# A change to a kernel

A Trainium2 kernel in Tile for eight cores. Each change is traced through the code before it is run; then its result is given, and at the end why.

## The inputs

From the reference program:

~~~python
D_MODEL = 2048
BATCH = 1
SEQ = 256
DEPTH = 2
N_EVEN = (DEPTH + 1) // 2
N_ODD = DEPTH // 2
EPS = 1e-6
D_FF = 4 * D_MODEL
GROUP_DIM = 128
D_A = D_MODEL // 2
D_B = D_MODEL - D_A
N_A_GROUPS = D_A // GROUP_DIM
CHUNK = 128
CONV_WIDTH = 31
D_AB_IN = 2 * D_A + 2 * D_B
N_HEADS = 16
Q_RANK = 512
KV_RANK = 512
NOPE_DIM = 128
ROPE_DIM = 64
V_DIM = 128
QK_DIM = NOPE_DIM + ROPE_DIM
D_MLA_IN = Q_RANK + KV_RANK + ROPE_DIM
ROPE_THETA = 10000.0
Q_BLOCK = 128
ATTN_SCALE = QK_DIM ** -0.5
kernel_name = "hybrid_sgu_conv_mla_adaln_trunk"
_drawn_inputs = setup_float32
def setup_float32(seed: int = 0) -> dict:
    key = jax.random.key(0)
    ks = jax.random.split(key, 32)
    f = jnp.float32
    nrm = lambda k, shp, sc: jax.random.normal(k, shp, f) * sc
    d = D_MODEL
    return {
        "x": nrm(ks[0], (BATCH, SEQ, d), 1.0),
        "c": nrm(ks[1], (BATCH, d), 1.0),
        "norm1_g": 1.0 + nrm(ks[2], (DEPTH, d), 0.02),
        "norm2_g": 1.0 + nrm(ks[3], (DEPTH, d), 0.02),
        "ada_w": nrm(ks[4], (DEPTH, d, 6 * d), 0.5 * d ** -0.5),
        "ada_b": nrm(ks[5], (DEPTH, 6 * d), 0.01),
        "mlp_w1": nrm(ks[6], (DEPTH, d, D_FF), d ** -0.5),
        "mlp_w2": nrm(ks[7], (DEPTH, D_FF, d), D_FF ** -0.5),
        "ab_w_in": nrm(ks[8], (N_EVEN, d, D_AB_IN), d ** -0.5),
        "sgu_norm_g": 1.0 + nrm(ks[9], (N_EVEN, N_A_GROUPS, GROUP_DIM), 0.02),
        "sgu_w": nrm(ks[10], (N_EVEN, N_A_GROUPS, CHUNK, CHUNK), CHUNK ** -0.5),
        "sgu_b": 1.0 + nrm(ks[11], (N_EVEN, N_A_GROUPS, CHUNK), 0.02),
        "conv_w": nrm(ks[12], (N_EVEN, CONV_WIDTH, D_B), CONV_WIDTH ** -0.5),
        "conv_b": nrm(ks[13], (N_EVEN, D_B), 0.01),
        "conv_ln_g": 1.0 + nrm(ks[14], (N_EVEN, D_B), 0.02),
        "conv_ln_b": nrm(ks[15], (N_EVEN, D_B), 0.01),
        "ab_w_out": nrm(ks[16], (N_EVEN, D_A + D_B, d), (D_A + D_B) ** -0.5),
        "mla_w_in": nrm(ks[17], (N_ODD, d, D_MLA_IN), d ** -0.5),
        "mla_q_norm_g": 1.0 + nrm(ks[18], (N_ODD, Q_RANK), 0.02),
        "mla_kv_norm_g": 1.0 + nrm(ks[19], (N_ODD, KV_RANK), 0.02),
        "mla_w_uq": nrm(ks[20], (N_ODD, Q_RANK, N_HEADS * QK_DIM), Q_RANK ** -0.5),
        "mla_w_ukv": nrm(ks[21], (N_ODD, KV_RANK, N_HEADS * (NOPE_DIM + V_DIM)), KV_RANK ** -0.5),
        "mla_q_head_g": 1.0 + nrm(ks[22], (N_ODD, QK_DIM), 0.02),
        "mla_k_head_g": 1.0 + nrm(ks[23], (N_ODD, QK_DIM), 0.02),
        "mla_w_out": nrm(ks[24], (N_ODD, N_HEADS * V_DIM, d), (N_HEADS * V_DIM) ** -0.5),
    }
def setup_float32(seed=0):
    import zlib
    import numpy as np
    out = dict(_drawn_inputs(seed))
    spreads = {}
    factors = {'norm1_g': 8.0,
     'norm2_g': 4.595,
     'sgu_norm_g': 24.179,
     'sgu_b': 8.0,
     'conv_b': 64.0,
     'conv_ln_g': 64.0,
     'conv_ln_b': 64.0,
     'mla_q_norm_g': 30.126,
     'mla_kv_norm_g': 34.966,
     'mla_q_head_g': 31.25,
     'mla_k_head_g': 27.158}
    for name, (base, spread) in spreads.items():
        noise = np.random.default_rng([zlib.crc32(name.encode()), seed]).standard_normal(out[name].shape)
        drawn = base * np.exp(spread * noise) if base else spread * noise
        out[name] = __import__('jax').numpy.asarray(drawn.astype(out[name].dtype))
    for name, factor in factors.items():
        out[name] = (out[name] * factor).astype(out[name].dtype)
    return out
def setup_inputs():
    return {k: jnp.asarray(v).astype(jnp.bfloat16) for k, v in setup_float32(0).items()}
~~~

## The kernel

This version passes the check below. Parts that the changes do not touch are left out, as marked.

~~~python
import numpy as np
import concourse.bass as bass
from concourse import mybir
T = ("core_a", "core_b", "hbm")
G = [list(range(8))]
F32 = mybir.dt.float32
F16 = mybir.dt.float16
BF = mybir.dt.bfloat16
FR = mybir.dt.float32r
AF = mybir.ActivationFunctionType
OP = mybir.AluOpType
AX = mybir.AxisListType
# ... lines 13 to 18 stand in the diff
        "norm1_g": (None, T),
        "norm2_g": (None, T),
        "mlp_w1": (None, None, T),
        "mlp_w2": (None, T, None),
        "sgu_norm_g": (None, T, None),
        "sgu_w": (None, T, None, None),
        "sgu_b": (None, T, None),
        "conv_w": (None, None, T),
        "conv_b": (None, T),
        "conv_ln_g": (None, T),
        "conv_ln_b": (None, T),
        "mla_w_in": (None, T, None),
# ... lines 31 to 43 left out
def _body(tc, ins, outs, es):
    nc = tc.nc
    ins = {k: v[tuple(slice(None) for _ in v.shape)] for k, v in ins.items()}
    out = outs[0]
    dve, act, pool, pe, sp = nc.vector, nc.scalar, nc.gpsimd, nc.tensor, nc.sync
    cpool = es.enter_context(tc.sbuf_pool(name="const", bufs=1))
    wp = es.enter_context(tc.sbuf_pool(name="wts", bufs=1))
    ap_ = es.enter_context(tc.sbuf_pool(name="acts", bufs=2))
    psp = es.enter_context(tc.psum_pool(name="psp", bufs=8))
    def acc(shape):
        return psp.tile(shape, F32, name="acc", tag="ps")
    def sm(shape, dt=F32):
        return psp.tile(shape, dt, name="sm", tag="ps")
    wdmas = []
    depth = [4]
    def wload(dst, src):
        d = sp.dma_start(out=dst, in_=src)
# ... lines 61 to 65 left out
        wdmas.append(d)
    pid = sp.partition_id()
    pida = act.partition_id()
    cin = cpool.tile([128, 16], BF, name="cin")
    act.dma_start(out=cin[:], in_=ins["c"][0].rearrange("(p k) -> p k", k=16))
    xin = cpool.tile([128, 2, 256], BF, name="xin")
    act.dma_start(out=xin[:], in_=ins["x"][0].rearrange("(h t) f -> t h f", t=128))
    rowa = cpool.tile([32, 128], BF, name="rowa")
# ... lines 74 to 79 left out
    rowb = cpool.tile([35, 128], BF, name="rowb")
    rowc = cpool.tile([12, 128], BF, name="rowc")
    vc = cpool.tile([128, 13], F32, name="vc")
    sguw = cpool.tile([128, 128], BF, name="sguw")
    sgub = cpool.tile([128, 128], BF, name="sgub")
# ... lines 85 to 101 left out
    def small_loads_mla():
        pool.dma_start(out=rowc[0:4, :], in_=ins["mla_q_norm_g"][0].rearrange("(m p) -> m p", p=128))
        pool.dma_start(out=rowc[4:8, :], in_=ins["mla_kv_norm_g"][0].rearrange("(m p) -> m p", p=128))
        pool.dma_start(out=rowc[8:9, 0:64], in_=ins["mla_k_head_g"][:, 128:192])
        pool.dma_start(out=rowc[8:9, 64:128], in_=ins["mla_k_head_g"][:, 128:192])
        pool.dma_start(out=rowc[9:10, :], in_=ins["mla_q_head_g"][:, 0:128])
        pool.dma_start(out=rowc[10:11, :], in_=ins["mla_k_head_g"][:, 0:128])
        pool.dma_start(out=rowc[11:12, 0:64], in_=ins["mla_q_head_g"][:, 128:192])
        pool.dma_start(out=rowc[11:12, 64:128], in_=ins["mla_q_head_g"][:, 128:192])
# ... lines 111 to 113 left out
    def load_ada(l, c):
        t = wp.tile([128, 16, 256], BF, name="ada", tag="ada", bufs=4)
        for k in range(0, 16, 4):
            wload(t[:, k:k + 4, :], ada_src[l][:, k:k + 4, bass.ds(pid * 256 + c * 2048, 256)])
        return t
    diag2 = [wp.tile([128, 16, 128], BF, name="diag", tag="w2", bufs=8) for _ in range(2)]
    adat = {}
    for c in (1, 0):
        adat[0, c] = load_ada(0, c)
    abin = {}
    absrc = ins["ab_w_in"][0].rearrange("(k p) (c f) -> p k c f", p=128, c=4)
    for c in (1, 0):
        for k in range(0, 16, 4):
            if k % 8 == 0:
                t = wp.tile([128, 8, 2, 128], BF, name="abin", tag="abin", bufs=4)
# ... lines 129 to 133 left out
    adat[0, 2] = load_ada(0, 2)
    about = []
    for i in range(2):
        t = wp.tile([128, 2048], BF, name="about", tag="about", bufs=2)
# ... lines 138 to 140 left out
        about.append(t)
    for c in (4, 3):
        adat[0, c] = load_ada(0, c)
    def load_w1(l):
        ts = []
        src = ins["mlp_w1"][l].rearrange("(k p) f -> p k f", p=128)
        for k in range(16):
            t = wp.tile([128, 1024], BF, name="w1", tag="w1", bufs=16)
            wload(t[:], src[:, k, :])
            ts.append(t)
        return ts
    def load_w2(l):
        ts = []
        src = ins["mlp_w2"][l].rearrange("(k p) f -> p k f", p=128)
        for k in range(8):
            t = wp.tile([128, 2048], BF, name="w2", tag="w2", bufs=8)
            for q in range(2):
                wload(t[:, q * 1024:(q + 1) * 1024], src[:, k, q * 1024:(q + 1) * 1024])
# ... lines 159 to 164 stand in the diff
    pool.memset(idb[:], 0.0)
    pool.affine_select(out=idb[:], in_=idb[:], compare_op=OP.not_equal, fill=1.0, base=0,
                       pattern=[[-1, 128]], channel_multiplier=1)
    pool.tensor_copy(out=id16[:], in_=idb[:])
    pool.tensor_copy(out=id32[:], in_=idb[:])
    ones32 = cpool.tile([128, 128], F32, name="ones32")
    dve.memset(ones32[:], 1.0)
    onesr = cpool.tile([128, 128], FR, name="onesr")
    dve.tensor_copy(out=onesr[:], in_=ones32[:])
    onesb = cpool.tile([128, 128], BF, name="onesb")
    dve.memset(onesb[:], 1.0)
    lnc = cpool.tile([128, 1], F32, name="lnc")
    dve.memset(lnc[:], 1.0 / 1024)
    o128 = cpool.tile([128, 128], BF, name="o128")
    dve.tensor_scalar(out=o128[:], in0=ones32[:], scalar1=1.0 / 128, scalar2=None, op0=OP.mult)
    o512 = cpool.tile([128, 128], BF, name="o512")
    dve.tensor_scalar(out=o512[:], in0=ones32[:], scalar1=1.0 / 512, scalar2=None, op0=OP.mult)
    ob64 = cpool.tile([128, 128], BF, name="ob64")
# ... lines 183 to 192 left out
    maskb = cpool.tile([128, 128], BF, name="maskb")
# ... lines 194 to 196 left out
    perm = cpool.tile([128, 128], FR, name="perm")
    for q in range(4):
        s = q ^ 1
        pool.tensor_copy(out=perm[:, q * 32:(q + 1) * 32], in_=id32[:, s * 32:(s + 1) * 32])
    act.preload_act_table_set("gelu_apprx_tanh_and_others")
    cth = cpool.tile([128, 16], F32, name="cth")
    act.activation(out=cth[:], in_=cin[:], func=AF.Tanh, scale=0.5)
# ... lines 204 to 206 left out
    cact = cpool.tile([128, 16], F16, name="cact")
    dve.scalar_tensor_tensor(out=cact[:], in0=cth[:], scalar=1.0, in1=ch[:], op0=OP.add, op1=OP.mult)
    vps = sm([128, 32], BF)
    pe.transpose(vps[:], rowa[:], idb[0:32, 0:32])
    va = cpool.tile([128, 32], F32, name="va")
    dve.tensor_copy(out=va[:], in_=vps[:])
    xT = []
    for h in range(2):
        ps = sm([128, 2, 128], BF)
        for j in range(2):
            pe.transpose(ps[:, j, :], xin[:, h, j * 128:(j + 1) * 128], idb[:])
        t = cpool.tile([128, 2, 128], F32, name=f"xT{h}")
        dve.tensor_copy(out=t[:], in_=ps[:])
        xT.append(t)
    def diag(k):
        return diag2[k // 16][:, k % 16, :]
    wst = cpool.tile([128, 128], BF, name="wst")
    vb = cpool.tile([128, 35], F32, name="vb")
    lnh = cpool.tile([128, 2], F32, name="lnh")
    def ab_consts():
        vps2 = sm([128, 35], BF)
        pe.transpose(vps2[:], rowb[:], idb[0:35, 0:35])
        dve.tensor_copy(out=vb[:], in_=vps2[:])
        wps = sm([128, 128], BF)
        pe.transpose(wps[:], sguw[:], idb[:])
        return wps
    def ab_diag(wps):
        for k in range(31):
            if k % 2 == 0:
                act.activation(out=diag(k), in_=idb[:], func=AF.Copy, scale=vb[:, k:k + 1])
            else:
                dve.tensor_scalar(out=diag(k), in0=idb[:], scalar1=vb[:, k:k + 1], scalar2=None, op0=OP.mult)
# ... lines 239 to 242 left out
    ybuf = cpool.tile([128, 30 + 256], F16, name="ybuf")
    dve.memset(ybuf[:, 0:30], 0.0)
    mod = [cpool.tile([128, 12], F32, name=f"mod{l}") for l in range(2)]
    der = [cpool.tile([128, 12], F32, name=f"der{l}") for l in range(2)]
    shc = [cpool.tile([128, 4], F16, name=f"shc{l}") for l in range(2)]
    def ada(l, c):
        wt = adat[l, c]
        ps = sm([128, 2])
        for j in range(2):
            for k in range(16):
                pe.matmul(ps[:, j:j + 1], lhsT=wt[:, k, j * 128:(j + 1) * 128], rhs=cact[:, k:k + 1],
                          start=(k == 0), stop=(k == 15))
        o = 8 + l * 12 + c * 2
        m = mod[l][:, c * 2:c * 2 + 2]
        dve.tensor_tensor(out=m, in0=ps[:], in1=va[:, o:o + 2], op=OP.add)
        if c in (1, 4):
            g = (0 if c == 1 else 4) + l * 2
            d = der[l][:, c * 2:c * 2 + 2]
            dve.scalar_tensor_tensor(out=d, in0=m, scalar=1.0, in1=va[:, g:g + 2], op0=OP.add, op1=OP.mult)
            dve.tensor_scalar(out=d, in0=d, scalar1=XS, scalar2=None, op0=OP.mult)
        elif c in (0, 3):
            q = 0 if c == 0 else 2
            dve.tensor_copy(out=shc[l][:, q:q + 2], in_=m)
        elif c == 5:
            dve.tensor_scalar(out=der[l][:, 10:12], in0=m, scalar1=64.0, scalar2=None, op0=OP.mult)
    def gs(l, n):
        return der[l][:, 2:4] if n == 1 else der[l][:, 8:10]
    def shf(l, n):
        return shc[l][:, 0:2] if n == 1 else shc[l][:, 2:4]
    def allgather(h, dst, src, pat):
        with tc.collective(replica_groups=G, shared_outs=[dst], sems=1, stream=f"s{h}") as cc:
            inc = cc.remote_dma_broadcast_einops(dst.bitcast(mybir.dt.uint16), src.bitcast(mybir.dt.uint16), remote_sem=cc.sems[0], repeat=pat)
            cc.wait_inc(cc.sems[0], inc, acquire=[dst])
    def alltoall(h, dst, src, pat):
        with tc.collective(replica_groups=G, shared_outs=[dst], sems=1, stream=f"s{h}") as cc:
            inc = cc.remote_dma_broadcast_einops(dst.bitcast(mybir.dt.uint16), src.bitcast(mybir.dt.uint16), remote_sem=cc.sems[0], rearrange=pat)
            cc.wait_inc(cc.sems[0], inc, acquire=[dst])
    pay = []
    for h in range(2):
        t = cpool.tile([128, 262], F16, name=f"pay{h}")
        dve.memset(t[:], 0.0)
        pay.append(t)
    def squares(h):
        sq = ap_.tile([128, 2, 128], BF, name="sq", tag="t5", bufs=9)
        act.activation(out=sq[:], in_=xT[h][:], func=AF.Square)
        return sq
    def stats(h):
        sq = squares(h)
        ps = sm([128, 1])
        for j in range(2):
            pe.matmul(ps[:], lhsT=sq[:, j, :], rhs=onesb[:, 0:1], start=(j == 0), stop=(j == 1))
        act.copy(out=pay[h][:, 260:262].bitcast(F32), in_=ps[:])
    def payload_shift(l, n):
        dve.tensor_copy(out=pay[0][:, 0:260].rearrange("p (j c) -> p j c", c=130)[:, :, 128:129],
                        in_=shf(l, n).unsqueeze(2))
    def payload(h, l, n):
        x = xT[h]
# ... lines 300 to 305 left out
    def gather_h(h):
        r = ap_.tile([128, 8, 262], F16, name="hg", tag="hg")
        allgather(h, r[:], pay[h][:], "R p f -> S p R f")
        return r
    def rstd_diag(r):
        st = ap_.tile([128, 4], F32, name="st", tag="st")
        dve.tensor_reduce(out=st[:, 0:1], in_=r[:, :, 260:262].bitcast(F32).rearrange("p r o -> p (r o)"),
                          axis=AX.X, op=OP.add)
        rs = rstd_col(st, 1.0 / 2048)
        dg = ap_.tile([128, 128], FR, name="dg", tag="t5", bufs=9)
        dve.tensor_scalar(out=dg[:], in0=id32[:], scalar1=rs, scalar2=1.0 / XS, op0=OP.mult, op1=OP.mult)
        return dg
    def rstd_bc(dg):
        ps = sm([128, 128])
        pe.matmul(ps[:], lhsT=onesr[:], rhs=dg[:], start=True, stop=True)
        rb = ap_.tile([128, 128], F32, name="rb", tag="rb")
        act.copy(out=rb[:], in_=ps[:])
        return rb
    def rstd_col(st, scale):
        dve.tensor_scalar(out=st[:, 1:2], in0=st[:, 0:1], scalar1=scale, scalar2=EPS, op0=OP.mult, op1=OP.add)
        pool.tensor_tensor(out=st[:, 2:3], in0=st[:, 1:2], in1=mhalf[:, 0:1], op=OP.pow)
        return st[:, 2:3]
    def bc(ap2, n, at=1):
        return ap2.unsqueeze(at).to_broadcast((ap2.shape[0], n, ap2.shape[1]) if at == 1 else (ap2.shape[0], ap2.shape[1], n))
    def kt(r, k):
        return r[:, k // 2, (k % 2) * 130:(k % 2) * 130 + 129]
    def out_proj(h, lhs, rhs, nk, kouter=False):
        y = ap_.tile([128, 16, 128], F16, name="yo", tag="yo")
        banks = {}
        order = [(b, k) for k in range(nk) for b in range(4)] if kouter else [(b, k) for b in range(4) for k in range(nk)]
        for b, k in order:
            if k == 0:
                banks[b] = acc([128, 4, 128])
            for d in range(4):
                dd = b * 4 + d
# ... lines 341 to 347 stand in the diff
            if b % 2 == 0:
                act.copy(out=y[:, b * 4:(b + 1) * 4, :], in_=banks[b][:])
            else:
                dve.tensor_copy(out=y[:, b * 4:(b + 1) * 4, :], in_=banks[b][:])
        r = ap_.tile([128, 8, 2, 128], F16, name="yr", tag="yr", bufs=3)
        alltoall(h, r[:], y[:], "R p (S j) t -> S p R j t")
        yr[h] = r
        yield
    yr = [None, None]
    def resid(h, r, gate):
        ps = sm([128, 2, 128])
        for R in range(8):
            pe.matmul(ps[:], lhsT=id16[:], rhs=r[:, R], start=(R == 0), stop=(R == 7))
        x = xT[h]
        for j in range(2):
            dve.scalar_tensor_tensor(out=x[:, j, :], in0=ps[:, j, :], scalar=gate[:, j:j + 1], in1=x[:, j, :],
                                     op0=OP.mult, op1=OP.add)
    ab = cpool.tile([128, 2, 2, 128], F16, name="ab")
# ... lines 366 to 372 left out
    def ab_mm(r, h, c):
        bk = acc([128, 2, 129])
        n = 129 if h == 0 else 128
        for k in range(16):
            for m in range(2):
                pe.matmul(bk[:, m, 0:n], lhsT=abin[c, k][:, m, :], rhs=kt(r, k)[:, 0:n],
                          start=(k == 0 and m == 0), stop=(k == 15 and m == 1))
        return bk
    def ab_evac(h, c, b, rb):
        if h == 0:
            act.copy(out=biasab[:, 2 * c:2 * c + 2], in_=b[:, :, 128])
            if c == 1:
                dve.tensor_scalar(out=hbias[:], in0=b[:, 1, 128:129], scalar1=0.5, scalar2=None, op0=OP.mult)
        t = ap_.tile([128, 2, 128], F32, name="abt", tag="t1k", bufs=6)
        dve.tensor_tensor(out=t[:], in0=b[:, :, 0:128], in1=bc(rb[:], 2), op=OP.mult)
        return t
    def ab_glu(h, t):
        sg = ap_.tile([128, 128], F32, name="sg", tag="t5", bufs=9)
        act.activation(out=sg[:], in_=t[:, 1, :], func=AF.Tanh, scale=0.5, bias=hbias[:])
        dve.tensor_scalar(out=sg[:], in0=sg[:], scalar1=0.5, scalar2=0.5, op0=OP.mult, op1=OP.add)
        dve.scalar_tensor_tensor(out=ybuf[:, 30 + h * 128:158 + h * 128], in0=t[:, 0, :], scalar=biasab[:, 2:3],
                                 in1=sg[:], op0=OP.add, op1=OP.mult)
    yc = cpool.tile([128, 2, 2, 128], F32, name="yc")
    def ab_conv(h):
        cps = sm([128, 128])
        for k in range(31):
            pe.matmul(cps[:], lhsT=diag(k), rhs=ybuf[:, h * 128 + k:h * 128 + k + 128], start=(k == 0), stop=(k == 30))
        act.activation(out=yc[:, 0, h], in_=cps[:], func=AF.Identity, bias=vb[:, 32:33])
        act.activation(out=yc[:, 1, h], in_=cps[:], func=AF.Square, bias=vb[:, 32:33])
    def ab_stats():
        sps = sm([128, 4])
# ... lines 404 to 406 left out
        sp_ = ap_.tile([128, 8], F16, name="lnp", tag="lnp")
        dve.tensor_tensor(out=sp_[:].bitcast(F32), in0=sps[:], in1=lneps[:], op=OP.add)
        lr = ap_.tile([128, 8, 8], F16, name="lnr", tag="lnr")
        allgather(0, lr[:], sp_[:], "R p f -> S p R f")
        return lr
    def ab_sgu(h, t):
        uv = ap_.tile([128, 2, 128], F16, name="uv", tag="t5", bufs=9)
        act.activation(out=uv[:, 1, :], in_=t[:, 1, :], func=AF.Gelu_apprx_tanh, bias=biasab[:, 1:2])
        yield
        vp = sm([128, 128], F16)
        pe.transpose(vp[:], uv[:, 1, :], id16[:])
        st = ap_.tile([128, 4], F32, name="st", tag="st")
        vsq = ap_.tile([128, 128], F32, name="vsq", tag="t5", bufs=9)
        act.activation(out=vsq[:], in_=vp[:], func=AF.Square, accum_out=st[:, 0:1])
        act.activation(out=uv[:, 0, :], in_=t[:, 0, :], func=AF.Gelu_apprx_tanh, bias=biasab[:, 0:1])
        rv = rstd_col(st, 1.0 / 128)
        yield
        vn = ap_.tile([128, 128], F16, name="vn", tag="t5", bufs=9)
        dve.tensor_scalar(out=vn[:], in0=vp[:], scalar1=rv, scalar2=None, op0=OP.mult)
        mp = sm([128, 128])
        pe.matmul(mp[:], lhsT=vn[:], rhs=wst[:], start=True, stop=True)
        yield
        mx = ap_.tile([128, 128], F32, name="mx", tag="t5", bufs=9)
        dve.scalar_tensor_tensor(out=mx[:], in0=mp[:], scalar=vb[:, 31:32], in1=sgub[:], op0=OP.mult, op1=OP.add)
        dve.tensor_tensor(out=ab[:, 0, h, :], in0=mx[:], in1=uv[:, 0, :], op=OP.mult)
        yield
    def ab_ln1(lr):
        s4 = ap_.tile([128, 4], F32, name="s4", tag="s4")
        dve.tensor_reduce(out=s4[:], in_=lr[:].bitcast(F32).rearrange("p r s -> p s r"), axis=AX.X, op=OP.add)
# ... lines 436 to 442 left out
    def ab_ln2(h, s4, v):
        dg = ap_.tile([128, 2, 128], FR, name="dg2", tag="t1k", bufs=6)
        dve.tensor_scalar(out=dg[:, 0, :], in0=id32[:], scalar1=v[:, 2 + h:3 + h], scalar2=None, op0=OP.mult)
        dve.tensor_scalar(out=dg[:, 1, :], in0=id32[:], scalar1=v[:, 2 + h:3 + h], scalar2=s4[:, h:h + 1],
                          op0=OP.mult, op1=OP.mult)
        ps = sm([128, 2, 128])
        pe.matmul(ps[:], lhsT=onesr[:], rhs=dg[:], start=True, stop=True)
        return ps
    def ab_ln3(h, ps):
        z = ap_.tile([128, 128], F32, name="z", tag="t5", bufs=9)
        dve.scalar_tensor_tensor(out=z[:], in0=yc[:, 0, h, :], scalar=lnh[:, 0:1], in1=ps[:, 0, :],
                                 op0=OP.mult, op1=OP.mult)
        z2 = ap_.tile([128, 128], F32, name="z2", tag="t5", bufs=9)
        dve.scalar_tensor_tensor(out=z2[:], in0=ps[:, 1, :], scalar=lnh[:, 0:1], in1=z[:],
                                 op0=OP.mult, op1=OP.subtract)
        th = ap_.tile([128, 128], F32, name="th", tag="t5", bufs=9)
        lt = act.activation(out=th[:], in_=z2[:], func=AF.Tanh, scale=-1.0, bias=lnh[:, 1:2])
        z3 = ap_.tile([128, 128], F32, name="z3", tag="t5", bufs=9)
        dve.tensor_scalar(out=z3[:], in0=z2[:], scalar1=-1.0, scalar2=lnh[:, 1:2], op0=OP.mult, op1=OP.add)
        return lt, th, z3
    def ab_ln4(h, th, z3):
# ... lines 464 to 507 stand in the diff
    W9 = 9 * 16
    PW = W9 + 32 + 10
    kT = cpool.tile([128, 2, 256], F16, name="kT")
    krz = cpool.tile([128, 2, 256], F16, name="krz")
    pool.memset(krz[:], 0.0)
    vt = cpool.tile([128, 2, 2, 128], F16, name="vt")
    mbias = cpool.tile([128, 10], F32, name="mbias")
    ln1 = []
    pls, crs = [None, None], [None, None]
    wqr = cpool.tile([128, 4, 128], BF, name="wqr")
    def mla_front(h):
        sq = squares(h)
        p = payload(h, 1, 1)
        yield
        n = 129 if h == 0 else 128
        banks = [acc([128, 3, n]) for _ in range(3)]
        pl = ap_.tile([128, 8, PW], F16, name="pl", tag="pl", bufs=1)
        for b in range(3):
            for q in range(3):
                m = b * 3 + q
                for j in range(2):
                    pe.matmul(banks[b][:, q, :], lhsT=win[j][:, m * 128:(m + 1) * 128],
                              rhs=p[:, j * 130:j * 130 + n], start=(j == 0), stop=(j == 1))
            o = pl[:, :, b * 48:(b + 1) * 48].rearrange("p s (m t) -> p s m t", t=16)
            i = banks[b][:, :, 0:128].rearrange("p m (s t) -> p s m t", t=16)
            (act.copy if b != 1 else dve.tensor_copy)(out=o, in_=i)
        sps = sm([128, 128])
        for j in range(2):
            pe.matmul(sps[:], lhsT=onesb[:], rhs=sq[:, j, :], start=(j == 0), stop=(j == 1))
        dve.tensor_copy(out=pl[:, :, W9:W9 + 32].bitcast(F32), in_=sps[:].rearrange("p (s t) -> p s t", t=16))
        if h == 0:
            for b in range(3):
                dve.tensor_copy(out=pl[:, :, W9 + 32 + b * 3:W9 + 35 + b * 3], in_=bc(banks[b][:, :, 128], 8))
            pool.memset(pl[:, :, PW - 1:PW], 0.0)
        else:
            pool.memset(pl[:, :, W9 + 32:PW], 0.0)
        r = ap_.tile([128, 8, PW], F16, name="plr", tag="yr", bufs=3)
        alltoall(h, r[:], pl[:], "R p S w -> S p R w")
        pls[h] = r
        yield
    def mla_mid(h):
        r = pls[h]
        ps = sm([128, PW])
        for R in range(8):
            pe.matmul(ps[:, 0:W9], lhsT=id16[:], rhs=r[:, R, 0:W9], start=(R == 0), stop=(R == 7))
        if h == 0:
            for R in range(8):
                pe.matmul(ps[:, W9 + 32:PW], lhsT=id16[:], rhs=r[:, R, W9 + 32:PW], start=(R == 0), stop=(R == 7))
        ms = ap_.tile([128, 16], F32, name="ms", tag="ms")
        dve.tensor_reduce(out=ms[:], in_=r[:, :, W9:W9 + 32].bitcast(F32).rearrange("p r t -> p t r"),
                          axis=AX.X, op=OP.add)
        ln1.append(act.activation(out=ms[:], in_=ms[:], func=AF.Ln, scale=1.0 / 2048, bias=epst))
        act.activation(out=ms[:], in_=ms[:], func=AF.Exp, scale=-0.5, bias=ln16[:])
        if h == 0:
            act.copy(out=mbias[:], in_=ps[:, W9 + 32:PW])
        yield
        c = ap_.tile([128, 9, 16], F32, name="c9", tag="c9")
        dve.tensor_tensor(out=c[:], in0=ps[:, 0:W9].rearrange("p (m t) -> p m t", t=16), in1=bc(ms[:], 9), op=OP.mult)
        dve.tensor_tensor(out=c[:], in0=c[:], in1=bc(mbias[:, 0:9], 16, at=2), op=OP.add)
        c2 = ap_.tile([128, 9, 16], BF, name="c92", tag="c92")
        act.activation(out=c2[:], in_=c[:], func=AF.Square)
        cg = ap_.tile([128, 9, 16], F32, name="cg", tag="cg")
        dve.tensor_tensor(out=cg[:], in0=c[:], in1=bc(vc[:, 0:9], 16, at=2), op=OP.mult)
        p2 = sm([128, 3, 16])
# ... lines 572 to 577 left out
        yield
        r2 = ap_.tile([128, 3, 16], F32, name="r2", tag="r2")
        act.activation(out=r2[:], in_=p2[:], func=AF.Ln, bias=epst)
        act.activation(out=r2[:], in_=r2[:], func=AF.Exp, scale=-0.5)
        cn = ap_.tile([128, 9, 16], F16, name="cn", tag="cn")
        kr = ap_.tile([128, 16], FR, name="kr", tag="kr")
        dve.tensor_tensor(out=kr[:], in0=cg[:, 8, :], in1=r2[:, 2, :], op=OP.mult)
        p3 = sm([128, 16])
        pe.matmul(p3[:], lhsT=perm[:], rhs=kr[:], start=True, stop=True)
        for g in range(2):
            dve.tensor_tensor(out=cn[:, 4 * g:4 * g + 4, :], in0=cg[:, 4 * g:4 * g + 4, :], in1=bc(r2[:, g, :], 4),
# ... lines 589 to 593 left out
        dve.tensor_tensor(out=cn[:, 8, :], in0=kr1[:], in1=kr2[:], op=OP.add)
        cr = ap_.tile([128, 8, 9, 16], F16, name="cr", tag="cr")
        allgather(h, cr[:].rearrange("p r m t -> p r (m t)"), cn[:].rearrange("p m t -> p (m t)"), "R p w -> S p R w")
        crs[h] = cr
        yield
    def mla_back(h):
        cr = crs[h]
        hs = slice(h * 128, (h + 1) * 128)
        nk = (h + 1) * 128
        nb = h + 1
        pk, pq, pv = acc([128, 2, 128]), acc([128, 3, 128]), acc([128, 2, 128])
        wq3 = [wuq[:, m, :].rearrange("p (e f) -> p e f", f=192) for m in range(4)]
# ... lines 606 to 609 left out
        sk = ap_.tile([128, 2, 128], BF, name="sk", tag="t1k", bufs=6)
        act.activation(out=sk[:], in_=pk[:], func=AF.Square)
        for m in range(4):
            pe.matmul(pq[:, 2, :], lhsT=wqr[:, m, :], rhs=cr[:, :, m, :], start=(m == 0), stop=(m == 3))
# ... lines 614 to 616 left out
        sq = ap_.tile([128, 3, 128], BF, name="sq3", tag="t15", bufs=2)
        act.activation(out=sq[:], in_=pq[:], func=AF.Square)
        q0 = ap_.tile([128, 128], FR, name="q0", tag="t5", bufs=9)
        dve.tensor_scalar(out=q0[:], in0=pq[:, 2, :], scalar1=vc[:, 11:12], scalar2=None, op0=OP.mult)
# ... lines 621 to 623 left out
        cT = ap_.tile([128, 4, 128], F16, name="cT", tag="cT")
        dve.tensor_copy(out=cT[:].rearrange("p m (r t) -> p m r t", t=16), in_=cr[:, :, 4:8, :].rearrange("p r m t -> p m r t"))
        nk_ = acc([128, 2, 128])
        pe.matmul(nk_[:], lhsT=o128[:], rhs=sk[:], start=True, stop=True)
        rk = ap_.tile([128, 2, 128], F32, name="rk", tag="t1k", bufs=6)
        act.activation(out=rk[:], in_=nk_[:], func=AF.Ln, bias=epst)
        act.activation(out=rk[:], in_=rk[:], func=AF.Exp, scale=-0.5)
        nq_ = acc([128, 3, 128])
        pe.matmul(nq_[:, 0:2, :], lhsT=o128[:], rhs=sq[:, 0:2, :], start=True, stop=True)
        pe.matmul(nq_[:, 2, :], lhsT=ob64[:], rhs=sq[:, 2, :], start=True, stop=True)
        pr_ = sm([128, 128])
        pe.matmul(pr_[:], lhsT=perm[:], rhs=q0[:], start=True, stop=True)
        for m in range(4):
            pe.matmul(pv[:], lhsT=cT[:, m, :], rhs=wk3[m][:, :, 128:256], start=(m == 0), stop=(m == 3))
        yield
        rq = ap_.tile([128, 3, 128], F32, name="rq", tag="t15", bufs=2)
        act.activation(out=rq[:], in_=nq_[:], func=AF.Ln, bias=epst)
        act.activation(out=rq[:], in_=rq[:], func=AF.Exp, scale=-0.5)
        q1 = ap_.tile([128, 128], F32, name="q1", tag="t5", bufs=9)
        dve.tensor_tensor(out=q1[:], in0=q0[:].bitcast(F32), in1=cos_t[:, hs], op=OP.mult)
        q2 = ap_.tile([128, 128], F32, name="q2", tag="t5", bufs=9)
        dve.tensor_tensor(out=q2[:], in0=pr_[:], in1=sin_t[:, hs], op=OP.mult)
        dve.tensor_tensor(out=q1[:], in0=q1[:], in1=q2[:], op=OP.add)
        dve.tensor_tensor(out=kT[:, :, hs], in0=pk[:], in1=rk[:], op=OP.mult)
        act.copy(out=vt[:, h, :, :], in_=pv[:])
        qT = ap_.tile([128, 3, 128], F16, name="qT", tag="t1k", bufs=6)
        dve.scalar_tensor_tensor(out=qT[:, 0:2, :], in0=pq[:, 0:2, :], scalar=vc[:, 12:13], in1=rq[:, 0:2, :],
                                 op0=OP.mult, op1=OP.mult)
        dve.tensor_tensor(out=qT[:, 2, :], in0=q1[:], in1=rq[:, 2, :], op=OP.mult)
        yield
        mxx = ap_.tile([128, 2], F32, name="mxx", tag="mxx")
        sums = ap_.tile([128, 2], F32, name="sme", tag="sme")
        pr = ap_.tile([128, 2, 256], F16, name="pr", tag="t1k", bufs=6)
        pT = ap_.tile([128, 2, 2, 128], F16, name="pT", tag="t1k", bufs=6)
        oT = ap_.tile([128, 2, 128], F16, name="oT", tag="t5", bufs=9)
        for e in range(2):
            sc = acc([128, nk])
            pe.matmul(sc[:], lhsT=qT[:, e, :], rhs=kT[:, e, 0:nk], start=True, stop=False)
            pe.matmul(sc[:], lhsT=qT[:, 2, :], rhs=krz[:, e, 0:nk], start=False, stop=False)
            pe.matmul(sc[:, h * 128:nk], lhsT=idb[:], rhs=maskb[:], start=False, stop=True)
            dve.tensor_reduce(out=mxx[:, e:e + 1], in_=sc[:], axis=AX.X, op=OP.max)
            dve.tensor_scalar(out=mxx[:, e:e + 1], in0=mxx[:, e:e + 1], scalar1=-SCALE, scalar2=None, op0=OP.mult)
            act.activation(out=pr[:, e, 0:nk], in_=sc[:], func=AF.Exp, scale=SCALE, bias=mxx[:, e:e + 1],
                           accum_out=sums[:, e:e + 1])
        yield
        tps = []
        for e in range(2):
            dve.reciprocal(out=sums[:, e:e + 1], in_=sums[:, e:e + 1])
            dr = ap_.tile([128, 128], F16, name="dr", tag="t5", bufs=9)
            dve.tensor_scalar(out=dr[:], in0=id16[:], scalar1=sums[:, e:e + 1], scalar2=None, op0=OP.mult)
            tp = sm([128, nb, 128])
# ... lines 675 to 680 stand in the diff
                pe.matmul(op_[:], lhsT=vt[:, b, e, :], rhs=pT[:, e, b, :], start=(b == 0), stop=(b == nb - 1))
            (act.copy if e == 0 else dve.tensor_copy)(out=oT[:, e, :], in_=op_[:])
# ... lines 683 to 697 stand in the diff
        stats(h)
        payload(h, l, n)
        rr[h] = gather_h(h)
    def step(g, n=1):
        for _ in range(n):
            next(g)
    def drain(g):
        for _ in g:
            pass
    E = mybir.EngineType
    es.enter_context(tc.manual_schedule(engines={E.PE, E.Activation, E.DVE}))
    for h in H:
        stats(h)
    wps = ab_consts()
    ada(0, 1)
    for h in H:
        payload(h, 0, 1)
    ada(0, 0)
    payload_shift(0, 1)
    for h in H:
        rr[h] = gather_h(h)
    ab_diag(wps)
    depth[0] = 4
    w2t = {0: load_w2(0)}
    adat[0, 5] = load_ada(0, 5)
    dg = rstd_diag(rr[0])
    bk0 = ab_mm(rr[0], 0, 1)
    rb0 = rstd_bc(dg)
    dg = rstd_diag(rr[1])
    ab_glu(0, ab_evac(0, 1, bk0, rb0))
    bk1 = ab_mm(rr[1], 1, 1)
    rb1 = rstd_bc(dg)
# ... lines 730 to 732 left out
    bk0 = ab_mm(rr[0], 0, 0)
# ... lines 734 to 736 left out
    step(g0)
    bk1 = ab_mm(rr[1], 1, 0)
    step(g0)
    g1 = ab_sgu(1, ab_evac(1, 0, bk1, rb1))
    s4, v4 = ab_ln1(lr)
    step(g1)
    step(g0)
    step(g1)
    ada(0, 2)
    lp0 = ab_ln2(0, s4, v4)
    step(g0)
    step(g1)
    lp1 = ab_ln2(1, s4, v4)
    lt0, th0, z0 = ab_ln3(0, lp0)
    step(g1)
    o0 = out_proj(0, lambda k: about[k], lambda k: ab[:, k, 0, :], 2, kouter=True)
    step(o0)
    ab_ln4(0, th0, z0)
    lt1, th1, z1 = ab_ln3(1, lp1)
    step(o0)
    ab_ln4(1, th1, z1)
    drain(o0)
    drain(out_proj(1, lambda k: about[k], lambda k: ab[:, k, 1, :], 2))
    for c in (4, 3):
        ada(0, c)
    payload_shift(0, 2)
    for h in H:
        resid(h, yr[h], mod[0][:, 4:6])
        next_h(h, 0, 2)
    small_loads_mla()
    for c in (1, 0):
        adat[1, c] = load_ada(1, c)
    win = []
    wsrc = ins["mla_w_in"][0].rearrange("(j p) f -> p j f", p=128)
    for j in range(2):
        t = wp.tile([128, 1152], BF, name="win", tag="abin", bufs=4)
        wload(t[:, 0:1088], wsrc[:, j])
        wload(t[:, 1088:1152], wsrc[:, j, 1024:1088])
        win.append(t)
    depth[0] = 3
    wukv = wp.tile([128, 4, 512], BF, name="wukv", tag="abin", bufs=4)
    wload(wukv[:], ins["mla_w_ukv"][0].rearrange("(m p) f -> p m f", p=128))
    wuq = wp.tile([128, 4, 384], BF, name="wuq", tag="abin", bufs=4)
    wload(wuq[:], ins["mla_w_uq"][0].rearrange("(m p) f -> p m f", p=128))
    wmo = []
    for i in range(2):
        t = wp.tile([128, 2048], BF, name="wmo", tag="about", bufs=2)
        for q in range(2):
            wload(t[:, q * 1024:(q + 1) * 1024], ins["mla_w_out"][0][i * 128:(i + 1) * 128, q * 1024:(q + 1) * 1024])
# ... lines 786 to 852 stand in the diff
~~~

## The check

Each version is built for the chip and then run in the instruction-level simulator with its race detector on. The run must end, and the outputs must be finite and agree with the reference within bounds. A version can fail by a data race, a semaphore race, a deadlock, NaN or inf, wrong values, a read of memory that it has not written, or a refusal by the build. The simulator fills memory that was never written with NaN and refuses most reads of bytes that still belong to an earlier tile. Tile gives a tile its slot at its first write; tiles of one tag take their slots in the order in which the code first writes them, while other ready work may be reordered; a deadlock over slots is found when the kernel is built.

## Change 1, to the kernel above

~~~diff
--- before.py
+++ after.py
@@ -13,6 +13,12 @@
 EPS = 1e-6
 XS = 1.0 / 16.0
 SCALE = 192 ** -0.5
+ORDER = """
+tab p p a05 vec a11 a10 sh1 r0 f0 f0 p p p i0 p p i0 p p late i0 wr
+r1 f1 f1 b0 b0 i1 b0 i1 a12 b0 b0 i1 b0 b0 b0 b0 b0 b0 a14 a13 sh2 b1 n0 b1 b1
+m0 m0 b1 d0 m0 m0 b1 m0 m0 b1 b1 b1 b1 b1 b1 m0 m0 n1 d1 m0 m0 m0 m0 m0 x0 x1
+m1 m1 m1 m1 m1 m1 m1 m1 m1 a15 gb q0 q0 q0 q0 q0 q0 q0 q0 q0 q1 q1 z0 q1 q1 z0 q1 q1 q1 q1 q1 z1 z1
+"""
 def input_shard_spec():
     return {
         "x": (None, None, T),
@@ -159,6 +165,12 @@
             ts.append(t)
         return ts
     w1t = {0: load_w1(0)}
+    wz = cpool.tile([128, 512], BF, name="wz")
+    dve.memset(wz[:], 0.0)
+    def warm(n):
+        ps = acc([128, 512])
+        for _ in range(n):
+            pe.matmul(ps[:], lhsT=idb[:], rhs=wz[:], start=True, stop=True)
     id16 = cpool.tile([128, 128], F16, name="id16")
     idb = cpool.tile([128, 128], BF, name="idb")
     id32 = cpool.tile([128, 128], F32, name="id32")
@@ -341,7 +353,7 @@
                 pe.matmul(banks[b][:, d, :], lhsT=lhs(k)[:, dd * 128:(dd + 1) * 128], rhs=rhs(k),
                           start=(k == 0 and d == 0), stop=(k == nk - 1 and d == 3))
             if k < nk - 1:
-                if kouter and b == 3:
+                if (kouter and b == 3) or (not kouter and nk == 8 and k == 3):
                     yield
                 continue
             yield
@@ -464,44 +476,111 @@
         dve.scalar_tensor_tensor(out=ab[:, 1, h, :], in0=th[:], scalar=1.0, in1=z3[:], op0=OP.add, op1=OP.mult)
     bias1 = [cpool.tile([128, 8], F32, name=f"bias1_{l}") for l in range(2)]
     aa = [None, None]
-    def mlp1(h, l, r, dg, kouter=False):
+    GR = {0: [(0, 3), (3, 6), (6, 8)], 1: [(0, 4), (4, 8)]}
+    def mlp1_mm(h, l, r, ps, m0, m1, k):
         n = 129 if h == 0 else 128
-        groups = [(0, 3), (3, 6), (6, 8)] if h == 0 else [(0, 4), (4, 8)]
-        ng = len(groups)
+        for m in range(m0, m1):
+            pe.matmul(ps[:, m - m0, :], lhsT=w1t[l][k][:, m * 128:(m + 1) * 128], rhs=kt(r, k)[:, 0:n],
+                      start=(k == 0 and m == m0), stop=(k == 15 and m == m1 - 1))
+    def mlp1_evac(h, l, a, rb, ps, m0, m1):
+        if h == 0:
+            dve.tensor_scalar(out=bias1[l][:, m0:m1], in0=ps[:, :, 128], scalar1=0.125, scalar2=None, op0=OP.mult)
+        t = ap_.tile([128, m1 - m0, 128], F32, name="mt", tag="t2k", bufs=2)
+        dve.tensor_tensor(out=t[:], in0=ps[:, :, 0:128], in1=bc(rb[:], m1 - m0), op=OP.mult)
+        u = ap_.tile([128, m1 - m0, 128], F16, name="mu_", tag="t1k", bufs=6)
+        for m in range(m0, m1):
+            act.activation(out=u[:, m - m0, :], in_=t[:, m - m0, :], func=AF.Relu, scale=0.125,
+                           bias=bias1[l][:, m:m + 1])
+        dve.tensor_tensor(out=a[:, m0:m1, :], in0=u[:], in1=u[:], op=OP.mult)
+    def mlp1(h, l, dg):
         a = ap_.tile([128, 8, 128], F16, name="a", tag="a")
         aa[h] = a
-        banks = [acc([128, m1 - m0, n]) for m0, m1 in groups]
-        order = [(k, g) for k in range(16) for g in range(ng)] if kouter else \
-                [(k, g) for g in range(ng) for k in range(16)]
+        n = 129 if h == 0 else 128
         rb = None
-        def evac(gi):
-            (m0, m1), ps = groups[gi], banks[gi]
-            if h == 0:
-                dve.tensor_scalar(out=bias1[l][:, m0:m1], in0=ps[:, :, 128], scalar1=0.125, scalar2=None, op0=OP.mult)
-            t = ap_.tile([128, m1 - m0, 128], F32, name="mt", tag="t2k", bufs=2)
-            dve.tensor_tensor(out=t[:], in0=ps[:, :, 0:128], in1=bc(rb[:], m1 - m0), op=OP.mult)
-            u = ap_.tile([128, m1 - m0, 128], F16, name="mu_", tag="t1k", bufs=6)
-            for m in range(m0, m1):
-                act.activation(out=u[:, m - m0, :], in_=t[:, m - m0, :], func=AF.Relu, scale=0.125,
-                               bias=bias1[l][:, m:m + 1])
-            dve.tensor_tensor(out=a[:, m0:m1, :], in0=u[:], in1=u[:], op=OP.mult)
-        for i, (k, g) in enumerate(order):
-            m0, m1 = groups[g]
-            for m in range(m0, m1):
-                pe.matmul(banks[g][:, m - m0, :], lhsT=w1t[l][k][:, m * 128:(m + 1) * 128], rhs=kt(r, k)[:, 0:n],
-                          start=(k == 0 and m == m0), stop=(k == 15 and m == m1 - 1))
-            if i == (len(order) * 3 // 8 if kouter else 12):
-                rb = rstd_bc(dg)
-            if not kouter and k == 15:
-                evac(g)
+        for g, (m0, m1) in enumerate(GR[h]):
+            ps = acc([128, m1 - m0, n])
+            for k in range(16):
+                mlp1_mm(h, l, rr[h], ps, m0, m1, k)
+                if g == 0 and k == 12:
+                    rb = rstd_bc(dg[h])
+                if k % 4 == 3 and k < 15:
+                    yield
+            yield
+            mlp1_evac(h, l, a, rb, ps, m0, m1)
+        yield
+    def mlp1_both(l, dg, lead=4):
+        banks = []
+        for h in range(2):
+            aa[h] = ap_.tile([128, 8, 128], F16, name="a", tag="a")
+            banks.append([acc([128, m1 - m0, 129 - h]) for m0, m1 in GR[h]])
+        rb = [None, None]
+        for i in range(16 + lead):
+            if i < 16:
+                for g, (m0, m1) in enumerate(GR[0]):
+                    mlp1_mm(0, l, rr[0], banks[0][g], m0, m1, i)
+                if i == 8:
+                    rb[0] = rstd_bc(dg[0])
+            if i == 16:
+                for g, (m0, m1) in enumerate(GR[0]):
+                    mlp1_evac(0, l, aa[0], rb[0], banks[0][g], m0, m1)
+            if i >= lead:
+                for g, (m0, m1) in enumerate(GR[1]):
+                    mlp1_mm(1, l, rr[1], banks[1][g], m0, m1, i - lead)
+                if i == 12:
+                    rb[1] = rstd_bc(dg[1])
+        for g, (m0, m1) in enumerate(GR[1]):
+            mlp1_evac(1, l, aa[1], rb[1], banks[1][g], m0, m1)
+    xtok, gateb = [], []
+    def final_prep(h):
+        ps = sm([128, 256])
+        for j in range(2):
+            pe.transpose(ps[:, j * 128:(j + 1) * 128], xT[h][:, j, :], id32[:])
+        t = ap_.tile([128, 256], F32, name="xtok", tag="t1k", bufs=6)
+        act.copy(out=t[:], in_=ps[:])
+        return t
+    def gate_prep():
+        dg = ap_.tile([128, 2, 128], FR, name="dg2", tag="t1k", bufs=6)
+        for j in range(2):
+            dve.tensor_scalar(out=dg[:, j, :], in0=id32[:], scalar1=der[1][:, 10 + j:11 + j], scalar2=None, op0=OP.mult)
+        ps = sm([128, 256])
+        pe.matmul(ps[:], lhsT=onesr[:], rhs=dg[:].rearrange("p j t -> p (j t)"), start=True, stop=True)
+        t = ap_.tile([128, 256], F32, name="gateb", tag="t1k", bufs=6)
+        act.copy(out=t[:], in_=ps[:])
+        gateb.append(t)
+    fin = [[None, None], [None, None]]
+    def mlp2_tok(h):
+        a = aa[h]
+        y = ap_.tile([128, 2, 8, 128], F16, name="yo", tag="yo")
+        wv = [w2t[1][k][:].rearrange("p (s j c) -> p s j c", s=8, j=2) for k in range(8)]
+        for j in range(2):
+            for q in range(2):
+                ps = acc([128, 4, 128])
+                for k in range(8):
+                    pe.matmul(ps[:], lhsT=a[:, k, :], rhs=wv[k][:, 4 * q:4 * q + 4, j, :], start=(k == 0), stop=(k == 7))
+                    if k == 3:
+                        yield
                 yield
-            elif kouter and g == ng - 1 and k % 4 == 3:
-                if k == 15:
-                    for gi in range(ng):
-                        evac(gi)
+                (act.copy if q == 0 else dve.tensor_copy)(out=y[:, j, 4 * q:4 * q + 4, :], in_=ps[:])
+            r = ap_.tile([128, 8, 128], F16, name="yrj", tag="yr", bufs=3)
+            alltoall(h, r[:], y[:, j].rearrange("p s c -> p (s c)"), "R p (S c) -> S p R c")
+            fin[h][j] = r
+        yield
+    def final(h):
+        og = ap_.tile([128, 8, 2, 128], BF, name="og", tag="hg")
+        for j in range(2):
+            r = fin[h][j]
+            ps = sm([128, 128])
+            for R in range(8):
+                pe.matmul(ps[:], lhsT=id16[:], rhs=r[:, R, :], start=(R == 0), stop=(R == 7))
+            t = ap_.tile([128, 128], F32, name="ft", tag="t5", bufs=9)
+            dve.tensor_tensor(out=t[:], in0=ps[:], in1=gateb[0][:, j * 128:(j + 1) * 128], op=OP.mult)
+            o = ap_.tile([128, 128], BF, name="ot", tag="ot")
+            dve.tensor_tensor(out=o[:], in0=t[:], in1=xtok[h][:, j * 128:(j + 1) * 128], op=OP.add)
+            allgather(h, og[:, :, j, :], o[:], "R p f -> S p R f")
+            if j == 0:
                 yield
-            elif k % 8 == 7 and not kouter:
-                yield
+        sp.dma_start(out=out[0, h * 128:(h + 1) * 128, :], in_=og[:].rearrange("p r j f -> p (r j f)"))
+        yield
     def mlp2(h, l, kouter=False):
         a = aa[h]
         return out_proj(h, lambda k: w2t[l][k], lambda k: a[:, k, :], 8, kouter)
@@ -675,6 +754,7 @@
             for b in range(nb):
                 pe.matmul(tp[:, b, :], lhsT=pr[:, e, b * 128:(b + 1) * 128], rhs=dr[:], start=True, stop=True)
             (act.copy if e == 0 else dve.tensor_copy)(out=pT[:, e, 0:nb, :], in_=tp[:])
+        yield
         for e in range(2):
             op_ = sm([128, 128])
             for b in range(nb):
@@ -683,15 +763,6 @@
         yield
         for _ in out_proj(h, lambda k: wmo[k], lambda k: oT[:, k, :], 2, kouter=True):
             yield
-    def tail(h):
-        ps = sm([128, 256])
-        for j in range(2):
-            pe.transpose(ps[:, j * 128:(j + 1) * 128], xT[h][:, j, :], id32[:])
-        o = ap_.tile([128, 256], BF, name="ot", tag="ot")
-        act.copy(out=o[:], in_=ps[:])
-        og = ap_.tile([128, 8, 256], BF, name="og", tag="hg")
-        allgather(h, og[:], o[:], "R p f -> S p R f")
-        sp.dma_start(out=out[0, h * 128:(h + 1) * 128, :], in_=og[:].rearrange("p r f -> p (r f)"))
     H = range(2)
     rr = [None, None]
     def next_h(h, l, n):
@@ -786,67 +857,45 @@
         wmo.append(t)
     adat[1, 2] = load_ada(1, 2)
     dgs = [rstd_diag(rr[h]) for h in H]
-    drain(mlp1(0, 0, rr[0], dgs[0], kouter=True))
-    drain(mlp1(1, 0, rr[1], dgs[1]))
+    mlp1_both(0, dgs)
     drain(mlp2(0, 0, kouter=True))
-    p1 = mlp2(1, 0)
-    step(p1)
-    ada(0, 5)
-    vps3 = sm([128, 12], BF)
-    pe.transpose(vps3[:], rowc[:], idb[0:12, 0:12])
-    dve.tensor_copy(out=vc[:, 0:12], in_=vps3[:])
-    dve.tensor_tensor(out=vc[:, 12:13], in0=vc[:, 9:10], in1=vc[:, 10:11], op=OP.mult)
-    pre = act.preload_act_table_set("natural_log_exp_and_others")
-    for c in (1, 0):
-        ada(1, c)
     depth[0] = 3
     for c in (4, 3):
         adat[1, c] = load_ada(1, c)
     w1t[1] = load_w1(1)
-    payload_shift(1, 1)
-    b0, f1, i0, i1, b1 = mla_back(0), mla_front(1), mla_mid(0), mla_mid(1), mla_back(1)
-    resid(0, yr[0], der[0][:, 10:12])
-    drain(mla_front(0))
-    step(p1, 2)
-    step(i0)
-    step(p1)
-    step(i0)
-    drain(p1)
-    w2t[1] = load_w2(1)
-    adat[1, 5] = load_ada(1, 5)
-    drain(i0)
-    dve.tensor_copy(out=wqr[:].rearrange("p m (e f) -> p m e f", f=64),
-                    in_=wuq[:].rearrange("p m (e f) -> p m e f", f=192)[:, :, :, 128:192])
-    resid(1, yr[1], der[0][:, 10:12])
-    drain(f1)
-    step(b0, 2)
-    step(i1)
-    step(b0)
-    step(i1)
-    ada(1, 2)
-    step(b0)
-    drain(i1)
-    drain(b0)
-    for c in (4, 3):
-        ada(1, c)
-    payload_shift(1, 2)
-    step(b1)
-    resid(0, yr[0], mod[1][:, 4:6])
-    next_h(0, 1, 2)
-    drain(b1)
-    m0 = mlp1(0, 1, rr[0], rstd_diag(rr[0]))
-    step(m0, 4)
-    resid(1, yr[1], mod[1][:, 4:6])
-    next_h(1, 1, 2)
-    dg1 = rstd_diag(rr[1])
-    drain(m0)
-    drain(mlp1(1, 1, rr[1], dg1))
-    ada(1, 5)
-    drain(mlp2(0, 1))
-    p1 = mlp2(1, 1)
-    step(p1, 2)
-    resid(0, yr[0], der[1][:, 10:12])
-    tail(0)
-    drain(p1)
-    resid(1, yr[1], der[1][:, 10:12])
-    tail(1)
+    def vecs():
+        vps3 = sm([128, 12], BF)
+        pe.transpose(vps3[:], rowc[:], idb[0:12, 0:12])
+        dve.tensor_copy(out=vc[:, 0:12], in_=vps3[:])
+        dve.tensor_tensor(out=vc[:, 12:13], in0=vc[:, 9:10], in1=vc[:, 10:11], op=OP.mult)
+    def wrope():
+        dve.tensor_copy(out=wqr[:].rearrange("p m (e f) -> p m e f", f=64),
+                        in_=wuq[:].rearrange("p m (e f) -> p m e f", f=192)[:, :, :, 128:192])
+    def late_loads():
+        w2t[1] = load_w2(1)
+        adat[1, 5] = load_ada(1, 5)
+    def after_mla(h):
+        resid(h, yr[h], mod[1][:, 4:6])
+        next_h(h, 1, 2)
+    pre = []
+    def table():
+        pre.append(act.preload_act_table_set("natural_log_exp_and_others"))
+    def dg_of(h):
+        dgs[h] = rstd_diag(rr[h])
+    gens = {"p": mlp2(1, 0), "i0": mla_mid(0), "i1": mla_mid(1), "f0": mla_front(0), "f1": mla_front(1),
+            "b0": mla_back(0), "b1": mla_back(1), "m0": mlp1(0, 1, dgs), "m1": mlp1(1, 1, dgs),
+            "q0": mlp2_tok(0), "q1": mlp2_tok(1), "z0": final(0), "z1": final(1)}
+    acts_ = {"vec": vecs, "wr": wrope, "tab": table, "late": late_loads, "w": lambda: warm(2),
+             "a05": lambda: ada(0, 5), "a11": lambda: ada(1, 1), "a10": lambda: ada(1, 0), "a12": lambda: ada(1, 2),
+             "a14": lambda: ada(1, 4), "a13": lambda: ada(1, 3), "a15": lambda: ada(1, 5),
+             "sh1": lambda: payload_shift(1, 1), "sh2": lambda: payload_shift(1, 2),
+             "r0": lambda: resid(0, yr[0], der[0][:, 10:12]), "r1": lambda: resid(1, yr[1], der[0][:, 10:12]),
+             "n0": lambda: after_mla(0), "n1": lambda: after_mla(1), "d0": lambda: dg_of(0), "d1": lambda: dg_of(1),
+             "x0": lambda: xtok.append(final_prep(0)), "x1": lambda: xtok.append(final_prep(1)), "gb": gate_prep}
+    for tok in ORDER.split():
+        if tok in gens:
+            next(gens[tok])
+        else:
+            acts_[tok]()
+    for g in gens.values():
+        assert next(g, None) is None, "a stage is not finished"
~~~

### Trace

1. Hunks in order.
- `ORDER`: a token string that fixes the program order of the second half.
- `wz` (1024 B per partition, const pool) and `warm`, which would take one `ps` bank.
- `out_proj`: an extra `yield` at k=3 when `nk == 8` and not `kouter`.
- `mlp1` is split into `mlp1_mm`, `mlp1_evac`, `mlp1` and `mlp1_both`. New: `final_prep`, `gate_prep`, `mlp2_tok`, `final`; tags t1k, yo, yr, hg, t5, ot.
- `mla_back`: one more `yield`. `tail` goes.
- Main: ada (1,4), (1,3) and `w1t[1]` loads are emitted earlier; generators are driven by tokens.

2. Do the token counts equal the yields? Too many raises StopIteration; too few loses code, because `assert next(g, None) is None` also holds when a bare yield is returned.
- `p`: four b with 2 yields each, plus the one after `yr[h] = r`, is 9. Tokens 2+3+2+2 = 9.
- f0 and f1 have 2 yields and 2 tokens. i0 and i1 have 3 printed yields and 3 tokens.
- `mla_back`: pv, qT, scores, the new one, oT make 5; `out_proj` with nk=2 kouter gives 1+4+1 = 6; sum 11. b0 tokens 2+1+2+6 = 11; b1 1+2+1+1+6 = 11.
- `m0`: 3 groups × 4 + 1 = 13; tokens 2+2+2+2+5 = 13. `m1`: 9 and 9.
- `mlp2_tok`: 2×2×2+1 = 9; q0 9, q1 2+2+5 = 9. `final`: 2 and 2.

Lines 572-577, 589-593, 606-609, 614-616 and 621-623 are left out; the printed yields already match the tokens.

3. Does each token find its values?
- a05 precedes r0, which reads `der[0][:, 10:12]`. a11, a10, sh1 precede f0. `vec` precedes the second i0, which needs `vc` and the rowc load. `wr` precedes b0.
- r1 needs `yr[1]` from p's ninth step; r1 stands after it.
- n0 needs a12 (`mod[1][:, 4:6]`), a14 (`der[1][:, 8:10]`), sh2 and `yr[0]` of b0's eleventh step. All precede it.
- m0 reads `dg[h]` at k=12 of group 0, its fourth step. d0 stands after the second step, and `dgs` is the same list object, so the new diagonal is seen. d1 precedes all m1.
- x0, x1 come after n1, the last change to `xT`. gb follows a15. z0 follows nine q0, so `fin[0][1]` is set; z1 follows nine q1.

4. PSUM: eight slots, with PE, ACT and DVE in program order. Can a first write need a slot whose last reader comes later?
- `mlp1_both`: i=0 takes 3 banks, i=4 takes 2 more, i=8 adds one for `rb[0]` (6), freed by its copy; i=12 likewise. At i=16 the three are read out.
- p step 2 leaves 1 open; a05, vec, a11, a10, r0 each take one briefly; f0 takes 3 plus `sps`: 5.
- b0's first step opens pk, pq, pv, nk_, nq_, pr_: 6, five live at its end, and the next token is b0 again.
- b1's first step leaves five; n0 then takes one for `resid` and one for `stats`: at most 7 if the first is still unread. Payload's lines are left out.
- m0 holds one bank while b1's out projection opens four: 5.
- q and z hold one or two. No cycle shows here.

5. Are the banks' accumulation flags kept? In `mlp1_both` h=0 and h=1 interleave, but each group has its own bank. For h=0, group (0,3) writes 3×129 = 387 columns, with start only at k=0, m=0; its later m start with their bits clear and overwrite. The Trainium skill's PSUM page allows this for disjoint columns. For h=1, 4×128 = 512 fills the bank exactly. In `mlp2_tok`, `[128, 4, 128]` is again 512.

6. ada tag, bufs=4. Loads of (1,4) and (1,3) now stand before ada(0,5), (1,1), (1,0), with (0,5), (1,1), (1,0), (1,2) occupying the four slots. Does that lock? (1,4) waits for PE's ada(0,5); that follows only two matmul steps of p, whose `w2t[0]` and `aa[1]` are earlier. (1,3) waits for ada(1,1), next. Neither waits on a load behind them: `w1t[1]` needs `w1t[0]` released by `mlp1_both`, already emitted. SP is not under `manual_schedule`. The lines inside `wload` are left out, but a chain back to earlier loads makes no loop.

7. SBUF tags.
- yr, bufs=3: yrA (read by r0), plr0 (i0 step 1), yrB (r1), plr1, b0's, b1's, then 00, 01, 10, 11. 10 is first written at q1's fifth step, after both z0, which free 00 and 01. At most 3 are live.
- t1k, bufs=6: xtok twice, one mu_ per group, then dg2 and gateb: about 5. Each is at most 1024 B.
- hg, bufs=2: og0 and og1 come after m0 and m1 last read `rr`. t5: oT, dg and a few temporaries stay below 9. The yo tile remains 4096 B.
- Space: `wz` adds 1024 B and ot falls from 2×512 to 2×256 B, net 512 B. Const tiles left out prevent a full total.

8. Is the new final path right? w2 column = s·256 + j·128 + c, as `"p (s j c)"` says. `lhsT=a[:, k, :]` puts tokens on partitions, so ps is [token, 4 destinations, c]. The alltoall `"R p (S c) -> S p R c"` gives r[token, R, c] for the core's own 128 columns. The id16 sum over R yields the total. `gate_prep`: ones.T @ diag(gate) places gate channel j·128+t in free column j·128+t on every partition, matching `gateb[0][:, j * 128:(j + 1) * 128]` and xtok's layout. The factor 64 in der undoes 0.125 squared, as before. og [p, r, j, f] flattens to r·256 + j·128 + f, the output column order. VectorE reads one PSUM input per instruction, within the limit of one.

9. Two alltoalls per h now follow on one stream without a data dependence between them: `y[:, 0]`, then `y[:, 1]`. The bytes sent and `yrj` slots are distinct, and each collective contains its own `cc.wait_inc(..., acquire=[dst])`. The semaphore handling in `tc.collective` is not printed; nothing shown lets an increment of the second meet the first's wait. The two og gathers write disjoint j slices, and the out DMA is emitted after both.

10. `warm` is never called ("w" is absent from ORDER), so idb's later definition is harmless. The table preload precedes Ln and Exp; after it only Copy, Square, Relu, Ln and Exp appear in the printed lines.

11. No fault stands. The riskiest new access is the fourth `yrj` tile in a three-slot tag; it is closed by the two `z0` before q1's fifth token. What remains is the unprinted collective machinery and the SBUF total. The forecast is a pass.

Verdict before the run: it passes the check (chance of passing: 80 in 100).

### Result

The version passed the check.

## Why change 1 passed

A near version deadlocked:

~~~text
concourse.bass_interp.DeadlockException: Deadlock detected!
Tile yo_2901 (needed by I-2911, InstTensorCopy from kernel.py::563) is waiting for a slot of tag 'yo' (without tag= or offset=, a tile's tag is its name) of pool 'acts' (bufs=2); all of that tag's slots are held by yo_2226, yo_2556.
If the tiles on a line above must be live at the same time, raise bufs= for their tag or give some of them another tag.
Core 0, ins I-2925, InstRemoteDMABroadcastHostgenTriggerAnt from kernel.py::290 deadlocked waiting for instruction I-2921, InstTensorCopy from kernel.py::563 to complete in instruction I-2925
[cut]
~~~

From that version to this one:

~~~diff
--- before.py
+++ after.py
@@ -16,6 +16,6 @@
 ORDER = """
 tab p p a05 vec a11 a10 sh1 r0 f0 f0 p p p i0 p p i0 p p late i0 wr
-r1 f1 f1 b0 b0 i1 b0 i1 a12 b0 b0 i1 b0 b0 b0 b0 b0 a14 a13 sh2 b1 n0 b1 b1
-m0 m0 b1 d0 m0 m0 b1 m0 m0 b1 b1 b1 b1 b1 m0 m0 n1 d1 m0 m0 m0 m0 m0 x0 x1
+r1 f1 f1 b0 b0 i1 b0 i1 a12 b0 b0 i1 b0 b0 b0 b0 b0 b0 a14 a13 sh2 b1 n0 b1 b1
+m0 m0 b1 d0 m0 m0 b1 m0 m0 b1 b1 b1 b1 b1 b1 m0 m0 n1 d1 m0 m0 m0 m0 m0 x0 x1
 m1 m1 m1 m1 m1 m1 m1 m1 m1 a15 gb q0 q0 q0 q0 q0 q0 q0 q0 q0 q1 q1 z0 q1 q1 z0 q1 q1 q1 q1 q1 z1 z1
 """
~~~

The easiest place to break is `ORDER`: its token counts must equal the steps of each generator. `mla_back` takes 11 steps: five yields up to `oT`, then six from `out_proj` with nk=2 and `kouter` (one after the k=0 pass, four before the copies, one after `yr[h] = r`). The passing string gives b0 2+1+2+6 and b1 1+2+1+1+6, 11 each. The near version gives 10 each.

At ten steps each generator stops before the copy of b=3 into `y`, before `alltoall`, before `yr[h] = r`. The last loop's `next(g, None)` then runs that step, and the assert accepts its bare yield. So both `yo` tiles stay live until after all tokens, while `mlp2_tok(0)` already wants a third. The message says so: tag 'yo' has bufs=2, held by yo_2226 and yo_2556 (b0's and b1's: no other earlier `yo` tile still has its `alltoall` to be emitted). The copies still owed to the two held tiles are those of b=3, which run on DVE. DVE is under `manual_schedule`, so these copies, emitted last, sit behind DVE's own q=1 copy into the tile that waits for a slot, and the sends that would release the slots come after them.

The deciding rule comes from the message: a third tile of a two-slot tag waits for a release. In the passing version both tiles are sent off at the eleventh step, before q0. Short of that, n0 would also have read the old `yr[0]` (not run).

On a chip. No chip run of this version is shown, and a pass in the simulator leaves that open.

The trace in hindsight. The forecast was right. Step 2 decided it: 11 steps and 11 tokens for both b0 and b1.

Step 2 is false in "too few loses code" for a generator one token short: the assert's own `next` emits the remaining step, late, and that late step is the near version's deadlock.

Step 7 gave `yo` only its size, 4096 B, and never counted its two slots, the tag that locked. Steps 2, 4, 6, 7 and 9 rested partly on left-out lines, the SBUF total or the unprinted collective code; the result settles those for the build and simulator only.

To carry over. When generators are stepped by a token list, count the yields of each, including those of a nested generator, against its tokens, and ask what a final `next(g, None)` check would still run and which pool slots stay held until then.
